# Two-stream transformer layers: gated recurrence, then attention, with modulation and feed-forward parts

A Trainium2 kernel in Tile, and a series of changes to it. Each change is traced through the code, then its result is given.

The kernel runs a latent stream of 512 tokens and a context stream of 256 tokens through a gated linear recurrence layer, an attention layer and their feed-forward parts. Each weight block, apart from the `ada` blocks and `w2`, is loaded by DMA into `raw` and split into `hi` and `lo`; `gemm_a` or `gemm_b` then accumulates products of the split weights and split activations in PSUM. Phases are Python generators that `merge` interleaves at a given ratio, so the order in which code is traced decides what precedes what. Most large SBUF tiles share 63 `u` slots, which `Plan` assigns from each tile's first and last use. Tile derives the semaphores between engines from the tiles that each instruction reads and writes.

## The inputs

The reference program's inputs, by name, type and shape:

~~~text
x: float32 [1, 512, 1024]
c: float32 [1, 1024]
ctx: float32 [1, 256, 1024]
c_ctx: float32 [1024]
ada_w: float32 [2, 1024, 6144]
ada_b: float32 [2, 6144]
norm_g: float32 [2, 4, 1024]
rec_w_in: float32 [1, 1024, 4128]
rec_w_out: float32 [1, 1024, 1024]
rec_lb_logits: float32 [2, 2, 512]
rec_w_g2: float32 [1, 2, 16, 256]
rec_b_g2: float32 [1, 2, 256]
rec_gn_a: float32 [1, 128]
rec_gn_b: float32 [1, 128]
att_w_qkv: float32 [1, 1024, 1536]
att_w_o: float32 [1, 1024, 1024]
att_sink: float32 [1, 16]
ffn_w_in: float32 [2, 1024, 5632]
ffn_w_out: float32 [2, 2816, 1024]
~~~

## The kernel

This version passes the check below. Parts that the changes do not touch are left out, as marked.

~~~python
from contextlib import ExitStack
import numpy as np
import concourse.bass as bass
import concourse.tile as tile
from concourse import mybir
from concourse._compat import with_exitstack
from concourse.tile_scheduler_rust import get_on_chip_tiles_read_by_instruction as tiles_read
from concourse.tile_scheduler_rust import get_on_chip_tiles_written_by_instruction as tiles_written
F32 = mybir.dt.float32
F32R = mybir.dt.float32r
U8 = mybir.dt.uint8
AF = mybir.ActivationFunctionType
ALU = mybir.AluOpType
AX = mybir.AxisListType
PSUM = bass.MemoryType.PSUM
P = 128
KD = 8
NT_L, NT_C = 512, 256
CH = 64
HID = 22
EPS = 1e-6
VEC = {}
# ... lines 23 to 26 left out
VEC_W = _o
class Stream:
    def __init__(self, name, nt):
        self.name = name
        self.nt = nt
        self.r = 512 // nt
        self.ntile = KD // self.r
        self.ntok = nt // P
        self.nch = nt // CH
        self.np = nt // P
@with_exitstack
def block_kernel(ctx, tc, plan, xT, cT, vecs, w2, cst, atm, rope, ada, rec_a, rec_v, rec_g, rec_o, qk_w, v_w, wo_w, ff_in, ff_out, out):
    nc = tc.nc
    mm = nc.tensor.matmul
    base = ctx.enter_context(tc.tile_pool(name="base", bufs=1))
    wp = ctx.enter_context(tc.tile_pool(name="wp", bufs=1))
    up = ctx.enter_context(tc.tile_pool(name="up", bufs=1))
    state = {"pools": [], "n": 0}
    def uid(s):
        state["n"] += 1
        return f"{s}{state['n']}"
    def slot(pool, cls, shape, dt, name):
        n = plan.take(cls)
        return pool.tile(shape, dt, name=plan.name(cls, n, uid(name)), tag=f"{cls}{plan.slot(cls, n)}", bufs=1)
    def ut(shape, dt=F32, name="u"):
        return slot(up, "u", shape, dt, name)
    hpool = {}
    def ht(shape, name):
        if hpool.get("n", 0) > 0:
            hpool["n"] -= 1
            return slot(hpool["p"], "h", shape, F32R, name)
        return ut(shape, F32R, name=name)
    NH2 = SLOTS["h"]
    HS = (slice(0, 256), slice(256, 512))
    SPL = 6
    DV, DY = True, False
    WB = 3
    WS = 2
    NX = 5
    NP = 12
    def sm(w, name="sm"):
        return slot(base, f"sm{w}_", [P, w], F32, name)
    V = base.tile([P, VEC_W], F32, name="vecs_sb")
    nc.sync.dma_start(out=V, in_=vecs)
    ident = base.tile([P, 128], F32, name="ident")
    nc.sync.dma_start(out=ident, in_=cst[:, 0:128])
    ones = base.tile([P, 1], F32, name="ones")
    nc.vector.memset(ones, 1.0)
    epsc = base.tile([P, 1], F32, name="epsc")
    nc.vector.memset(epsc, EPS)
    def vec(n, a=None, b=None):
        s, e = VEC[n]
        if a is None:
            return V[:, s:e]
        return V[:, s + a : s + b]
    SL, SC = Stream("l", NT_L), Stream("c", NT_C)
    def load_x(st, src):
        ts = []
        for i in range(st.ntile):
            t = ut([P, st.r, st.nt], name="x" + st.name)
            nc.sync.dma_start(out=t, in_=src[:, i * st.r : (i + 1) * st.r, :])
            ts.append(t)
        return ts
    def ch(tiles, st, k):
        return tiles[k // st.r][:, k % st.r, :]
    cfg = {"hi": "p", "lo": "d", "n": 0, "pri": 0, "evp": 150, "ll": False}
    def wload(src, n):
        with ExitStack() as es:
            if cfg["pri"]:
                es.enter_context(tc.high_priority(offset=cfg["pri"]))
            raw = wp.tile([P, 1024], F32, name=uid("raw"), tag="raw", bufs=WB + 1)
            nc.sync.dma_start(out=raw[:, :n], in_=src)
            hi = wp.tile([P, 1024], F32R, name=uid("whi"), tag="whi", bufs=WB)
            lo = wp.tile([P, 1024], F32R, name=uid("wlo"), tag="wlo", bufs=WB)
            q = cfg["n"]
            cfg["n"] += 1
            if cfg["hi"][q % len(cfg["hi"])] == "p":
                nc.gpsimd.tensor_scalar(hi[:, :n], raw[:, :n], 1.0, 0.0, ALU.mult, ALU.add)
            else:
                nc.scalar.copy(hi[:, :n], raw[:, :n])
            (nc.gpsimd if cfg["lo"][q % len(cfg["lo"])] == "p" else nc.vector).tensor_sub(
                lo[:, :n], raw[:, :n], hi[:, :n].bitcast(F32))
        return hi, lo
    def whold(src, n=1024):
        out_ = []
        with ExitStack() as es:
            if cfg["pri"]:
                es.enter_context(tc.high_priority(offset=cfg["pri"]))
            raw = wp.tile([P, 1024], F32, name=uid("raw"), tag="raw", bufs=WB + 1)
# ... lines 116 to 128 left out
        return out_
    def wparts(src, n, key, hold):
        if hold is None:
            return [wload(src, n) + (n // 128,)]
        if key not in hold:
            hold[key] = [(hi, lo, min(4, (n - 512 * i) // 128)) for i, (hi, lo) in enumerate(whold(src, n))]
        return hold[key]
    def gemm_a(ps, wparts, ahi, alo, st, sl=slice(None)):
        acc3(ps, wparts, [(ch(ahi, st, k)[:, sl], ch(alo, st, k)[:, sl]) for k in range(sum(w[2] for w in wparts))])
    def acc3(ps_, wparts, act):
        ws = [(hi[:, j * 128 : (j + 1) * 128], lo[:, j * 128 : (j + 1) * 128]) for hi, lo, nk in wparts for j in range(nk)]
        q = []
# ... lines 141 to 144 left out
        for i, (a, b) in enumerate(q):
            mm(ps_, a, b, start=(i == 0), stop=(i == len(q) - 1))
    def gemm_b(ps, whalves, ahi, alo, st, tt):
        t = slice(tt * 128, (tt + 1) * 128)
        kp = KD // len(whalves)
        for k in range(KD):
# ... lines 151 to 154 left out
            mm(ps, ah, lo[:, s], start=False, stop=False)
            mm(ps, al, hi[:, s], start=False, stop=(k == KD - 1))
    pmm = ctx.enter_context(tc.tile_pool(name="pmm", bufs=1, space=PSUM))
    PB = {"mm": 2, "tr": 2, "o": 1, "kv": 3}
    PC = {"mm": "", "tr": "", "o": "", "kv": ""}
    def ps(tag, shape=(P, 512)):
        c = PC[tag]
        if c in SLOTS:
            return slot(pmm, c, list(shape), F32, "ps_" + tag)
        return pmm.tile(list(shape), F32, name=uid("ps_" + tag), tag=tag, bufs=PB[tag])
    rr = {"tags": ["mm"], "i": 0}
    lane = {}
    def follow(key, ins):
        if key is not None:
            k = (key, str(ins.ins.engine))
            if k in lane:
                tc.add_manual_dep(ins.ins, lane[k], mybir.DependencyInfo(mybir.DependencyClass.NoSync,
# ... lines 172 to 174 left out
    def psg():
        t = rr["tags"][rr["i"] % len(rr["tags"])]
        rr["i"] += 1
        return ps(t)
    s32 = base.tile([P, KD, 62], F32, name="s32")
    nc.vector.memset(s32, 0.0)
    nc.scalar.activation(s32[:, :, 30:32], vec("c").rearrange("p (k j) -> p k j", j=2), AF.Silu)
    adat = ["mm"]
    arx = [lambda: ut([P, 512], name="ar") if SLOTS["ar"] == 0 else slot(up, "ar", [P, 512], F32, "ar")]
    def ada_gen(l, parts, dst, hfs=(0, 1)):
        for part in parts:
            if part not in dst:
                dst[part] = base.tile([P, 2, 8], F32, name=uid("ada"), tag="ada", bufs=14)
        prods = [(part, hf) for hf in hfs for part in parts]
        n = len(prods)
        if n == 0:
            return
        r = ps(adat[0])
        for i, (part, hf) in enumerate(prods):
            for q in range(4):
                for j in range(2):
                    raw = arx[0]()
                    nc.sync.dma_start(out=raw, in_=ada[l, part * 2 + hf, q, :, j * 512 : (j + 1) * 512])
                    k = 2 * q + j
                    g = k % 4
                    mm(r[32 * g : 32 * g + 32, :], s32[:, k, 30 - 2 * i : 62 - 2 * i], raw,
                       start=(i == 0 and k < 4), stop=(i == n - 1 and k >= 4), tile_position=(0, 32 * g))
                yield
        rs = ut([P, 512], name="adr")
        nc.scalar.copy(rs, r)
        tr = ps("tr")
        for t in range(4):
            nc.tensor.transpose(tr[:, t * 128 : (t + 1) * 128], rs[:, t * 128 : (t + 1) * 128], ident)
        red = ut([P, 4, 32], name="ared")
        nc.vector.tensor_reduce(red, tr.rearrange("p (t g r) -> p t r g", t=4, r=32), AX.X, ALU.add)
        for i, (part, hf) in enumerate(prods):
            cc = l * 48 + part * 8 + hf * 4
            nc.vector.tensor_add(dst[part][:, :, hf * 4 : hf * 4 + 4], red[:, :, 2 * i : 2 * i + 2].rearrange("p t r -> p r t"),
                                 vec("adab", cc, cc + 4).unsqueeze(1).to_broadcast([P, 2, 4]))
        yield
    def ng(l, i):
        return vec("ng", (l * 4 + i) * 8, (l * 4 + i) * 8 + 8)
    def scale_vec(a, g, plus_one, o=None, hfs=(0, 1)):
        o = o or base.tile([P, 2, 8], F32, name=uid("gv"), tag="ada", bufs=14)
        for hf in [slice(4 * h, 4 * h + 4) for h in hfs]:
            g_ = g[:, hf].unsqueeze(1).to_broadcast([P, 2, 4])
            if plus_one:
                nc.vector.scalar_tensor_tensor(o[:, :, hf], a[:, :, hf], 1.0, g_, ALU.add, ALU.mult)
            else:
                nc.vector.tensor_mul(o[:, :, hf], a[:, :, hf], g_)
        return o
    class Acc:
        def __init__(self, st, dve=False):
            self.st = st
            self.t = [None, None]
            self.seen = [set(), set()]
            self.n = 0
            self.dve = dve
            self.extra = []
        def add(self, src, sl, sv=None, own=False):
            if own:
                t = ut([P, self.st.r, self.st.nt], name="sq")
# ... lines 237 to 248 left out
            new = {(t_, r) for t_ in range(sl.start, sl.stop, P) for r in (range(self.st.r) if sv is None else (sv,))}
            if not new & self.seen[i]:
                self.seen[i] |= new
                nc.scalar.activation(d, src, AF.Square)
# ... lines 253 to 257 left out
    def rstd_bc(acc, sl):
        st = acc.st
        n = (sl.stop - sl.start) // P
        with ExitStack() as es:
            if 0:
                es.enter_context(tc.high_priority(offset=0))
            pst = ps("tr")
            for i in range(n):
                t0 = sl.start + i * 128
                src = [t[:, r, t0 : t0 + 128] for t, s_ in zip(acc.t, acc.seen) for r in range(st.r) if (t0, r) in s_]
                src += [t[:, r, t0 - a.start : t0 - a.start + 128] for t, a in acc.extra if a.start <= t0 < a.stop
                        for r in range(t.shape[1])]
                for q, v in enumerate(src):
                    mm(pst[:, i : i + 1], v, ones, start=(q == 0), stop=(q == len(src) - 1))
            sd = sm(4, "sd")
            nc.scalar.activation(sd[:, :n], pst[:, :n], AF.Sqrt, bias=epsc, scale=1.0 / 1024.0)
            rs = sm(4, "rs")
            nc.vector.reciprocal(rs[:, :n], sd[:, :n])
            bc = ps("tr")
            for i in range(n):
                mm(bc[:, i * 128 : (i + 1) * 128], rs[:, i : i + 1].to_broadcast([P, P]), ident, start=True, stop=True)
        return bc[:, : n * P].unsqueeze(1).to_broadcast([P, st.r, n * P])
    def preload_sqrt():
        d = sm(4, "pre")
        tc.keep_in_program_order(nc.scalar.activation(d[:, 0:1], ones, AF.Sqrt))
    def full(st):
        return slice(0, st.nt)
    def sumsq(tiles, st):
        a = Acc(st)
        for t in tiles:
            a.add(t, full(st))
        return a
    def norm_mod(tiles, acc, G, sh, j, u, sl, st=None):
        if acc is not None:
            st = acc.st
            bc = rstd_bc(acc, sl)
            yield
        late = []
        key = uid("nm") if 1 else None
        def low(i, t):
            if acc is None and 0:
                follow(key, nc.vector.tensor_sub(u[1][i][:, :, sl], t, u[0][i][:, :, sl].bitcast(F32)))
                return
            for r in range(st.r):
                k = i * st.r + r
                follow(key, nc.vector.scalar_tensor_tensor(u[1][i][:, r, sl], t[:, r, :], sh[:, j, k : k + 1],
                                                           u[0][i][:, r, sl].bitcast(F32), ALU.add, ALU.subtract))
        for i in range(st.ntile):
            t = ut([P, st.r, st.nt], name="nt")[:, :, sl] if acc is not None else tiles[i][:, :, sl]
            for r in range(st.r):
                k = i * st.r + r
                g_ = G[:, j, k : k + 1]
                if acc is not None:
                    follow(key, nc.vector.scalar_tensor_tensor(t[:, r, :], tiles[i][:, r, sl], g_, bc[:, r, :],
                                                               ALU.mult, ALU.mult))
                elif 0:
                    nc.scalar.activation(t[:, r, :], t[:, r, :], AF.Identity, bias=sh[:, j, k : k + 1], scale=g_)
                    continue
                else:
                    follow(key, nc.vector.tensor_scalar(t[:, r, :], t[:, r, :], g_, None, ALU.mult))
                nc.scalar.activation(u[0][i][:, r, sl], t[:, r, :], AF.Identity, bias=sh[:, j, k : k + 1])
            if acc is None and 0:
                nc.scalar.copy(u[0][i][:, :, sl], t)
            late.append((i, t))
            if len(late) > 1:
                low(*late.pop(0))
            yield
        for v_ in late:
            low(*v_)
        yield
    def residual(tiles, ys, yacc, gg, j, xacc, sl, pat=""):
        st = yacc.st
        bc = rstd_bc(yacc, sl)
        key = uid("res") if 1 else None
        yield
        for i in range(st.ntile):
            y = ys[i][:, :, sl]
            p_ = pat and pat[i] == "p"
            if p_:
                for r in range(st.r):
                    k = i * st.r + r
                    follow(key, nc.vector.scalar_tensor_tensor(y[:, r, :], y[:, r, :], gg[:, j, k : k + 1], bc[:, r, :],
                                                               ALU.mult, ALU.mult))
                follow(key, nc.gpsimd.tensor_add(tiles[i][:, :, sl], tiles[i][:, :, sl], y))
            else:
                follow(key, nc.vector.tensor_mul(y, y, bc))
            for r in range(0 if p_ else st.r):
                k = i * st.r + r
                follow(key, nc.vector.scalar_tensor_tensor(tiles[i][:, r, sl], y[:, r, :], gg[:, j, k : k + 1],
                                                    tiles[i][:, r, sl], ALU.mult, ALU.add))
            if xacc is not None:
                xacc.add(tiles[i][:, :, sl], sl, None, i >= st.ntile - 0)
            yield
    def new_u(st, alloc=None):
        return tuple([(alloc or ut)([P, st.r, st.nt], F32R, name="u" + n_) for _ in range(st.ntile)] for n_ in "hl")
    def evac_y(st, m, p_, ys, yacc, sl):
        with tc.high_priority(offset=cfg["evp"]):
            nc.scalar.copy(ch(ys, st, m)[:, sl], p_)
            yacc.add(p_, sl, m % st.r, m >= KD - 0)
    def new_ys(st, name="y"):
        return [ut([P, st.r, st.nt], name=name) for _ in range(st.ntile)]
    def proj_out(st, src, nparts, a, ys, yacc, ms, sl):
        n = sl.stop - sl.start
        for m in ms:
            parts = []
            for q in range(nparts):
                s_, w = src(m, q)
                hi, lo = wload(s_, w)
                parts.append((hi, lo, w // 128))
            p_ = psg()[:, :n]
            gemm_a(p_, parts, a[0], a[1], st, sl)
            evac_y(st, m, p_, ys, yacc, sl)
            yield
    def new_h(st, n=HID):
        return tuple([ht([P, st.r, st.nt], name="h" + n_) for _ in range(n // st.r)] for n_ in "hl")
    def ffn_in(st, l, u, h, ms, sl, m0=0, hold=None, keep=()):
        n = sl.stop - sl.start
        for m in ms:
            pg = []
            for q in range(2):
                w = wparts(ff_in[l, m, q], 1024, (m, q), hold if (m, q) in keep else None)
                p_ = psg()[:, :n]
                gemm_a(p_, w, u[0], u[1], st, sl)
                pg.append(p_)
                if q == 0:
                    yield
            s = ut([P, st.nt], name="fs")[:, :n]
            with tc.high_priority(offset=cfg["evp"]):
                nc.scalar.activation(s, pg[0], AF.Silu)
                nc.vector.tensor_mul(s, s, pg[1])
            hh = ch(h[0], st, m - m0)[:, sl]
            nc.scalar.copy(hh, s)
            nc.vector.tensor_sub(ch(h[1], st, m - m0)[:, sl], s, hh.bitcast(F32))
            yield
    def out_part(l, h, k0, nk, ys, yacc, ms, sl, first, last, hold=None, keep=()):
        n = sl.stop - sl.start
        for m in ms:
            parts = []
            for a in range(0, nk, 8):
                b = min(nk, a + 8)
                parts += wparts(ff_out[l, m, :, (k0 + a) * 128 : (k0 + b) * 128], (b - a) * 128, (m, a),
                                hold if m in keep else None)
            p_ = psg()[:, :n]
            gemm_a(p_, parts, h[0], h[1], SL, sl)
            y = ys[m][:, 0, sl]
            with tc.high_priority(offset=150):
# ... lines 404 to 407 left out
                if last:
                    yacc.add(y, sl, 0, m >= KD - 0)
            yield
    def ffn_src(l):
        def src(m, q):
            a, b = (0, 1024, 2048, 2816)[q : q + 2]
            return ff_out[l, m, :, a:b], b - a
        return src
    def ffn_out(st, l, h, ys, yacc, ms, sl):
        return proj_out(st, ffn_src(l), 3, h, ys, yacc, ms, sl)
    def engines(ph):
        cfg["pri"] = {}.get(ph, 200)
        cfg["ll"] = ph in []
        cfg["hi"], cfg["lo"] = {'co': ['a', 'ddp'], 'rb': ['p', 'ddp'], 'ci': ['a', 'd'], 'kv': ['a', 'ddp'], 'wo': ['pa', 'd'], 'l0': ['a', 'd'], 'f1': ['a', 'd'], 'lo2': ['p', 'dp'], 'kw': ['a', 'd']}.get(ph, ("p", "d"))
    def drain(*gens):
        for g in gens:
            for _ in g:
                pass
    def seq(*gens):
        for g in gens:
            yield from g
    def call(f):
        f()
        yield
    def merge(main, side, ratio):
        acc = 0.0
        for _ in main:
            acc += ratio
            while acc >= 1.0:
                acc -= 1.0
                next(side, None)
            yield
        yield from side
    lbm, lb, oml = (base.tile([P, 8], F32, name=n) for n in ("lbm", "lb", "oml"))
    e0, e1 = base.tile([P, 8], F32, name="lbe0"), base.tile([P, 8], F32, name="lbe1")
    nc.vector.tensor_max(lbm, vec("lb0"), vec("lb1"))
    nc.vector.tensor_sub(e0, vec("lb0"), lbm)
    nc.vector.tensor_sub(e1, vec("lb1"), lbm)
    nc.scalar.activation(e0, e0, AF.Exp)
    nc.scalar.activation(e1, e1, AF.Exp)
    nc.vector.tensor_add(e1, e0, e1)
    nc.vector.reciprocal(e1, e1)
    nc.vector.tensor_mul(lb, e0, e1)
    nc.vector.tensor_scalar(oml, lb, -1.0, 1.0, ALU.mult, ALU.add)
    V0 = ExitStack()
    gp = V0.enter_context(tc.tile_pool(name="gp", bufs=1))
    nx = [NX]
    def xt(shape, dt, name):
        if nx[0] > 0:
            nx[0] -= 1
            return gp.tile(shape, dt, name=uid(name), tag="ux", bufs=NX)
        return ut(shape, dt, name=name)
    FC, FL = full(SC), full(SL)
    ada0 = {}
    G1 = None
    uc = new_u(SC)
    if 0:
        arx[0] = lambda: gp.tile([P, 512], F32, name=uid("ar"), tag="ux", bufs=NX)
    ul = new_u(SL, xt)
    xl0, xl0n = [], []
    def pre_lat():
        xl0.extend(load_x(SL, xT))
        a_ = sumsq(xl0, SL)
        yield
# ... lines 472 to 480 left out
    XE = 0
# ... lines 482 to 505 left out
    C = gp.tile([P, 520 + 128], F32, name="cst_sb")
    nc.sync.dma_start(out=C, in_=cst[:, 128:])
    smask = C[:, 0:520]
    mk = gp.tile([P, 128], U8, name="mk_sb")
    nc.vector.tensor_copy(mk, C[:, 520:648])
    w2s = gp.tile([32, 512], F32, name="w2_sb")
    nc.sync.dma_start(out=w2s, in_=w2)
    drain(norm_mod(xcn, None, G1, ada0[0], 1, uc, FC, st=SC))
    def norm_lat0():
        if XE == 0:
            yield from pre_lat()
        if 1:
            yield from norm_mod(xl0n, None, G1, ada0[0], 0, ul, FL, st=SL)
        else:
            yield from norm_mod(xl0, xl0n[0], G1, ada0[0], 0, ul, FL)
    def v8(t, st):
        return t.rearrange("p r (c i) -> p (r c) i", i=CH)
    def b65(t):
        return t.rearrange("p (c i) -> p c i", i=65)
    NG = 4
    gpad = [gp.tile([P, 520], F32, name=f"gpad{i}") for i in range(NG)]
# ... lines 527 to 529 left out
    H = (slice(0, 64), slice(64, 128))
    ALLP = slice(0, P)
# ... lines 532 to 534 left out
    def proj_one(st, idx, u):
        hi, lo = wload(rec_a[idx], 1024)
        p_ = psg()[:, : st.nt]
        gemm_a(p_, [(hi, lo, KD)], u[0], u[1], st)
        return p_
# ... lines 540 to 643 left out
    def decay(bx, d, rows):
        b3 = b65(bx)
        mid = b3[rows, :, 32:33].to_broadcast([rows.stop - rows.start, 8, CH])
        if d == 0:
            return b3[rows, :, 1:65], mid
        return mid, b3[rows, :, 0:64]
    def edge(bx, d, rows, DL, BM):
        b3 = b65(bx)
        a = (DL, BM) if d == 0 else (BM, DL)
        nc.gpsimd.tensor_sub(a[0][rows], b3[rows, :, 64:65], b3[rows, :, 32:33])
        nc.gpsimd.tensor_copy(a[1][rows], b3[rows, :, 32:33])
    def flat8(t, st, i):
        return t[:, i * st.r : (i + 1) * st.r, :].rearrange("p r c -> p (r c)").unsqueeze(2)
    def scan_gate():
        bx = gp.tile([P, 520], F32, name=uid("bx"), tag="bx", bufs=2)
        g = gpad[gi[0] % NG]
        nc.vector.tensor_tensor_scan(bx, smask, g, 0.0, ALU.mult, ALU.add)
        gi[0] += 1
        return bx
    def trans_a(st, d, DL, BM):
        n = st.nch
        e = base.tile([P, n, 4], F32, name=uid("ex"), tag=f"exA{st.name}", bufs=2)
# ... lines 666 to 678 left out
    def kT_of(kd, st, tt):
        tr = ps("tr")
        for h in range(4):
            nc.tensor.transpose(tr[:, h * 128 : (h + 1) * 128], ch(kd, st, h)[:, tt * 128 : (tt + 1) * 128], ident)
        k_ = ut([P, 512], name="kT")
        nc.scalar.copy(k_, tr)
        return k_
# ... lines 686 to 701 left out
    def new_t():
        return gp.tile([P, 4, CH], F32, name=uid("T"), tag="T", bufs=6)
    def run_o(o, ops, hs):
        for i in range(2):
            for s in range(2):
                if i < len(ops[s]):
                    a, b = ops[s][i]
                    mm(o[64 * s : 64 * s + 64, hs], a, b, start=(i == 0), stop=(i == len(ops[s]) - 1))
    def o_stats(o, ss):
        sq = ut([P, 512], name="osq")
        nc.scalar.activation(sq, o, AF.Square)
        nc.vector.tensor_reduce(ss, sq.rearrange("p (h v) -> p h v", h=4), AX.X, ALU.add)
    def o_rstd(st, ss):
        nc.scalar.activation(ss, ss, AF.Sqrt, bias=epsc, scale=1.0 / 128.0)
        rs = base.tile([P, st.ntok, 4], F32, name=uid("ors"), tag=f"ors{st.name}", bufs=2)
        nc.vector.reciprocal(rs, ss)
        return rs
    def gla_a(st):
# ... lines 720 to 724 left out
        T = [None] * npair
        ob = [None] * npair
        ss = base.tile([P, npair, 4], F32, name=uid("oss"), tag=f"oss{st.name}", bufs=2)
        for d in (1, 0):
            qd, kd = [], []
            DL = base.tile([P, 4, n], F32, name=uid("dl"), tag=f"dlA{st.name}", bufs=2)
            BM = base.tile([P, 4, n], F32, name=uid("bm"), tag=f"bmA{st.name}", bufs=2)
# ... lines 732 to 745 left out
            for i in range(nt4):
# ... lines 747 to 749 left out
                E = ut([P, st.r, st.nt], name="E")
# ... lines 751 to 762 left out
            R = carry.get(("A", d), (None,))[0]
            for tt in range(npair) if d == 0 else range(npair - 1, -1, -1):
# ... lines 765 to 772 left out
                S = [None, None]
                for s in (0, 1) if d == 0 else (1, 0):
# ... lines 775 to 778 left out
                    if not (is_l and c == (n - 1 if d == 0 else 0)):
                        kv3 = kv_of(kT, f.vA, c)
                        R = ut([P, 4, 128], name="R")
# ... lines 782 to 819 left out
    def gk(st):
        return "gk" + st.name if st.name in 'l' else None
    def gla_b_feat(st):
# ... lines 823 to 825 left out
        DL = base.tile([P, 4, n], F32, name=uid("dl"), tag=f"dlB{st.name}")
        BM = base.tile([P, 4, n], F32, name=uid("bm"), tag=f"bmB{st.name}")
# ... lines 828 to 836 left out
        for i in range(nt4):
# ... lines 838 to 847 left out
            for r in range(st.r):
                h = i * st.r + r
                hp = H[h % 2]
                for d in range(2):
                    E = ut([P, st.nt], name="exB")[hp]
# ... lines 853 to 860 left out
        e = base.tile([P, n, 4], F32, name=uid("ex"), tag=f"exB{st.name}")
# ... lines 862 to 865 left out
        if "B" in carry:
            D = carry["B"][1]
# ... lines 868 to 875 left out
    def gla_b(st):
# ... lines 877 to 882 left out
        ss = base.tile([P, npair, 4], F32, name=uid("oss"), tag=f"oss{st.name}", bufs=2)
        Rf, Rb = carry["B"][0] if "B" in carry else (None, None)
        S = [ut([P, 4, 128], name="SB") for _ in range(n)]
        def eb(c, r):
            return e[r, c, :].unsqueeze(2).to_broadcast([64, 4, 128])
# ... lines 888 to 905 left out
        for tt in range(npair):
            T = [new_t(), new_t()]
# ... lines 908 to 963 left out
    def rec_out(st, y, ys, yacc):
        gn = vec("gn")
        for m in range(KD):
            raw = wp.tile([P, 1024], F32, name=uid("raw"), tag="raw", bufs=WB + 1)
            nc.sync.dma_start(out=raw, in_=rec_o[m])
            hi = wp.tile([P, 1024], F32R, name=uid("whi"), tag="whi", bufs=WB)
            lo = wp.tile([P, 1024], F32R, name=uid("wlo"), tag="wlo", bufs=WB)
# ... lines 971 to 981 left out
    def setpri(v):
        cfg["pri"] = v
        return iter(())
    def settags(v):
        rr["tags"] = v
        return iter(())
    def late(f):
        yield from f()
    cfg["pri"] = 0
    SH = 0
    zside = iter(())
    if SH:
        order = [(s, h) for s in [2, 0, 1] for h in range(4)]
        n1 = 8
        ga, rest = rec_group_a2(3, norm_lat0(), order, n1)
        drain(seq(ga, rec_v_group(SC, 0, uc)))
    else:
        rest = iter(())
# ... lines 1000 to 1003 left out
        cfg["pri"] = 200
        drain(merge(seq(ga, rec_v_group(SC, 0, uc)), norm_lat0(), 0.7))
    rr["tags"] = ["mm"]
    engines("rb")
    rr["tags"] = ['mm']
    drain(merge(seq(rest, rec_group_b(SC, uc), rec_v_group(SC, 1, uc), rec_group_g(SC, uc)), seq(gla_a(SC), gla_b_feat(SC)), 2.8))
    engines("la")
    adat[0] = 'kv'
    rr["tags"] = ['mm', 'mm', 'kv']
    ycs, yoc, yac = new_u(SC), new_ys(SC), Acc(SC)
    drain(merge(merge(seq(rec_v_group(SL, 0, ul)) if SH else seq(rec_group_a(SL, ul), rec_v_group(SL, 0, ul)), ada_gen(0, (2, 4, 3, 5), ada0), 1.8),
                seq(gla_b(SC), gate_y(SC, 0, ycs), gate_y(SC, 1, ycs), rec_out(SC, ycs, yoc, yac)), 2.0))
    gg1 = scale_vec(ada0[2], ng(0, 1), False)
    G2 = scale_vec(ada0[4], ng(0, 2), True)
    gg2 = scale_vec(ada0[5], ng(0, 3), False)
    uc2 = new_u(SC)
    def ctx_mid():
        nonlocal xc
        xc = load_x(SC, cT)
        xa = Acc(SC, DV)
        yield from residual(xc, yoc, yac, gg1, 1, xa, FC, {'ln1': 'pppppppp', 'lw1': 'dpdpdpdp', 'lw0': 'pdddpddd', 'la0': 'dpdpdpdd', 'la1': 'dpdpdpdd', 'ln0': 'dddpdddp', 'cm': 'pdddpddd', 'lm': 'dddpdddp'}.get("cm", ""))
        yield from norm_mod(xc, xa, G2, ada0[3], 1, uc2, FC)
    ada1 = {}
    side = {"a": lambda: seq(gla_a(SL), gla_b_feat(SL), ctx_mid()),
            "b": lambda: seq(gla_a(SL), ctx_mid(), gla_b_feat(SL)),
            "c": lambda: seq(merge(gla_a(SL), ctx_mid(), 0.3), gla_b_feat(SL)),
            "d": lambda: seq(ctx_mid(), gla_a(SL), gla_b_feat(SL))}["c"]()
    engines("lb")
    rr["tags"] = ['mm']
    main_ = seq(rec_group_b(SL, ul), rec_v_group(SL, 1, ul), rec_group_g(SL, ul))
    if 0 == 0:
        drain(merge(main_, side, 3.6))
    else:
        drain(merge(merge(main_, side, 3.6), ada_gen(1, (0, 1, 2, 3, 4, 5)[:0], ada1), 1.5))
    yls, yol, yal = new_u(SL), new_ys(SL), Acc(SL)
    hc = new_h(SC)
    engines("ci")
    rr["tags"] = ["mm", "mm", "kv"]
    drain(merge(ffn_in(SC, 0, uc2, hc, range(HID), FC), seq(gla_b(SL), gate_y(SL, 0, yls), gate_y(SL, 1, yls)), 0.8))
    engines("ro")
    drain(rec_out(SL, yls, yol, yal))
    V0.close()
    H2 = ExitStack()
    hpool["p"], hpool["n"] = H2.enter_context(tc.tile_pool(name="h2", bufs=1)), NH2
    yc2, ya2 = new_ys(SC), Acc(SC)
    u2 = []
    xl = None
    xla = Acc(SL, DV)
    def lat_mid():
        nonlocal xl
        xl = load_x(SL, xT)
        yield from residual(xl, yol, yal, gg1, 0, xla, FL, {'ln1': 'pppppppp', 'lw1': 'dpdpdpdp', 'lw0': 'pdddpddd', 'la0': 'dpdpdpdd', 'la1': 'dpdpdpdd', 'ln0': 'dddpdddp', 'cm': 'pdddpddd', 'lm': 'dddpdddp'}.get("lm", ""))
        u2.extend(new_u(SL))
        yield from norm_mod(xl, xla, G2, ada0[3], 0, u2, FL)
    engines("co")
    drain(merge(ffn_out(SC, 0, hc, yc2, ya2, range(KD), FC), lat_mid(), 3.8))
    rr["tags"] = ["mm", "mm", "kv", "kv", "kv"]
    xca = Acc(SC, DV)
    adat[0] = "o"
    GA = 13
    hl0 = new_h(SL, GA)
    side = seq(residual(xc, yc2, ya2, gg2, 1, xca, FC, {'ln1': 'pppppppp', 'lw1': 'dpdpdpdp', 'lw0': 'pdddpddd', 'la0': 'dpdpdpdd', 'la1': 'dpdpdpdd', 'ln0': 'dddpdddp', 'cm': 'pdddpddd', 'lm': 'dddpdddp'}.get("c2", "")), ada_gen(1, tuple([0, 1, 2, 3, 4]), ada1))
    yl2, yla2 = new_ys(SL), Acc(SL, DY)
    def lat_ffn0():
        nonlocal hl0
        yield from ffn_in(SL, 0, u2, hl0, range(GA), FL)
        yield from out_part(0, hl0, 0, GA, yl2, yla2, range(KD), FL, True, False)
        hl0 = new_h(SL, HID - GA)
        yield from ffn_in(SL, 0, u2, hl0, range(GA, HID), FL, GA)
        if 7 & 1:
            preload_sqrt()
    engines("l0")
    drain(merge(lat_ffn0(), side, 0.7))
    G1 = scale_vec(ada1[1], ng(1, 0), True)
    uc3 = new_u(SC)
    hold_o = {}
    po = lambda ms, sl: out_part(0, hl0, GA, HID - GA, yl2, yla2, ms, sl, False, True, hold_o, [5, 6])
    engines("lo")
    drain(merge(po(range(SPL), FL), norm_mod(xc, xca, G1, ada1[0], 1, uc3, FC), 1.0))
    KVW = {}
    def kv_weights():
        for idx in (8, 9):
            KVW[idx] = whold(qk_w[idx])
            yield
        KVW["v"] = []
        for q in range(2):
            KVW["v"] += whold(v_w[q])
            yield
    engines("kw")
    hpool["n"] = NH2
    kp = 2
    if kp == 0:
        drain(kv_weights(), po(range(SPL, KD), HS[0]))
    elif kp == 1:
        drain(po(range(SPL, KD), HS[0]), kv_weights())
    elif kp == 2:
        drain(merge(po(range(SPL, KD), HS[0]), kv_weights(), 1.5))
    engines("lo2")
    xla = Acc(SL, DV)
    u3 = new_u(SL)
    def lat_next(h):
        yield from residual(xl, yl2, yla2, gg2, 0, xla, HS[h], {'ln1': 'pppppppp', 'lw1': 'dpdpdpdp', 'lw0': 'pdddpddd', 'la0': 'dpdpdpdd', 'la1': 'dpdpdpdd', 'ln0': 'dddpdddp', 'cm': 'pdddpddd', 'lm': 'dddpdddp'}.get("ln%d" % h, ""))
        yield from norm_mod(xl, xla, G1, ada1[0], 0, u3, HS[h])
    if "kv" == "po0":
        drain(ada_gen(1, tuple([]), ada1))
    drain(merge(po(range(SPL, KD), HS[1]), lat_next(0), 6.0))
    if "kv" == "po":
        drain(ada_gen(1, tuple([]), ada1))
    RP = [ut([P, 512], name="rope") for _ in range(2)]
    for i in range(2):
        nc.sync.dma_start(out=RP[i], in_=rope[:, i, :])
    cosT, sinT = RP
    KCH, KCL = ([ut([P, 2, 256], F32R, name="KC") for _ in range(2)] for _ in range(2))
    KLH, KLL = ([ut([P, 512], F32R, name="KL") for _ in range(4)] for _ in range(2))
    VT2 = [ut([P, 2, 256], name="VT") for i in range(3)]
    VT = [VT2[i // 2][:, i % 2, :] for i in range(6)]
    def kcols(t, kv, c0, n):
        if c0 < 256:
            return (KCH, KCL)[t][kv // 2][:, kv % 2, c0 : c0 + n]
        return (KLH, KLL)[t][kv][:, c0 - 256 : c0 - 256 + n]
# ... lines 1124 to 1143 left out
    def qk_proj(idx, u, st, sl):
        w = [(hi, lo, 4) for hi, lo in KVW[idx]] if idx in KVW else [wload(qk_w[idx], 1024) + (KD,)]
        p_ = psg()[:, : sl.stop - sl.start]
        gemm_a(p_, w, u[0], u[1], st, sl)
        return p_
    def v_proj(st, u, tts, t0):
        for tt in tts:
            p_ = psg()[:, :256]
            gemm_b(p_, KVW["v"], u[0], u[1], st, tt)
            nc.scalar.copy(VT[t0 + tt], p_)
            yield
# ... lines 1155 to 1162 left out
    def kv_lat(h):
        for m in range(2):
            y = roped(qk_proj(8 + m, u3, SL, HS[h]), HS[h])
            k_stack(y, m, 256 + HS[h].start, 256)
            yield
        yield from v_proj(SL, u3, (2 * h, 2 * h + 1), 2)
    QS = {}
# ... lines 1170 to 1188 left out
    ap_ = P1.enter_context(tc.tile_pool(name="att", bufs=1))
    AM = ap_.tile([P, 640 + 512], F32, name="atm_sb")
    nc.sync.dma_start(out=AM, in_=atm)
    drain(q_lat(range(4)))
    OT = [tuple([ut([P, 2, 256], F32R, name="O" + n_) for _ in range(4)] for n_ in "hl") for _ in range(2)]
    def att(b, kv):
# ... lines 1195 to 1210 left out
        for g in range(4):
            q = QS[kv * 4 + g][:, b * 128 : (b + 1) * 128]
            pt_ = ap_.tile([P, 640], F32, name=uid("P"), tag="P", bufs=NP)
# ... lines 1214 to 1241 left out
        for g in range(4):
# ... lines 1243 to 1245 left out
            else:
                (nc.gpsimd if e_ == "p" else nc.vector).tensor_scalar(Ps[g][:, :nk], Ps[g][:, :nk], rd[:, g : g + 1], 0.0, ALU.mult, ALU.add)
        yield "a"
        o = ps("o")
        for j, kt in enumerate(ktiles):
            tr = ps("tr")
            for g in range(4):
                nc.tensor.transpose(tr[:, g * 128 : (g + 1) * 128], Ps[g][:, j * 128 : (j + 1) * 128], ident)
# ... lines 1254 to 1258 left out
            for i in range(2):
                mm(o[64 * i : 64 * i + 64, :256], VT[kt][:, kv * 64 : kv * 64 + 64], t_[:, 256 * i : 256 * i + 256],
                   start=(j == 0), stop=(j == len(ktiles) - 1))
            yield
# ... lines 1263 to 1268 left out
    def piped(units, depth):
        live = []
        for u_ in units:
            g_ = att(*u_)
            for t in g_:
                yield
                if t == "a":
                    break
            live.append(g_)
            if len(live) > depth:
                yield from live.pop(0)
        yield from seq(*live)
    AD = 0
    rr["tags"] = ["mm"]
    if "kv" == "q":
        drain(ada_gen(1, tuple([]), ada1))
    engines("at")
    drain(merge(piped([(b, kv) for kv in (0, 1) for b in (0, 1)], AD), q_lat(range(4, 8)), 0.09))
    drain(piped([(b, kv) for kv in (2, 3) for b in (0, 1)], AD))
    yw, ywa, xla1 = new_ys(SL), Acc(SL, DY), Acc(SL, DV)
    hold_w = {}
    def wo(h):
        for m in range(KD):
            p_ = psg()[:, :256]
            gemm_a(p_, wparts(wo_w[m], 1024, m, hold_w if m in [0, 1] else None), OT[h][0], OT[h][1], SC)
            evac_y(SL, m, p_, yw, ywa, HS[h])
            yield
    u4 = []
    gg1 = scale_vec(ada1[2], ng(1, 1), False)
    G2 = scale_vec(ada1[4], ng(1, 2), True)
    def lat_next2(h):
        yield from residual(xl, yw, ywa, gg1, 0, xla1, HS[h], {'ln1': 'pppppppp', 'lw1': 'dpdpdpdp', 'lw0': 'pdddpddd', 'la0': 'dpdpdpdd', 'la1': 'dpdpdpdd', 'ln0': 'dddpdddp', 'cm': 'pdddpddd', 'lm': 'dddpdddp'}.get("lw%d" % h, ""))
        if not u4:
            u4.extend(new_u(SL))
        yield from norm_mod(xl, xla1, G2, ada1[3], 0, u4, HS[h])
    drain(merge(piped([(b, kv) for kv in range(4) for b in (2, 3)], AD), wo(0), 0.09))
    if 7 & 4:
        preload_sqrt()
    engines("wo")
    drain(merge(wo(1), lat_next2(0), 2.5))
    adat[0] = 'o'
    drain(ada_gen(1, tuple([5]), ada1))
    gg2b = scale_vec(ada1[5], ng(1, 3), False)
    P1.close()
    rr["tags"] = ["mm", "mm", "kv", "kv", "kv"]
    H3 = ctx.enter_context(tc.tile_pool(name="h2b", bufs=1))
    hpool["p"], hpool["n"] = H3, NH2
    GB = 13
    hl1 = new_h(SL, GB)
    N0 = 5
    engines("f1")
    hold_f = {}
    kf = [(m, q) for m in range(2) for q in range(2)]
    drain(merge(seq(ffn_in(SL, 1, u4, hl1, range(N0), HS[0], 0, hold_f, kf),
                    ffn_in(SL, 1, u4, hl1, range(N0), HS[1], 0, hold_f, kf)), lat_next2(1), 2.2))
    yf, yfa = new_ys(SL), Acc(SL, DY)
    drain(ffn_in(SL, 1, u4, hl1, range(N0, GB), FL), out_part(1, hl1, 0, GB, yf, yfa, range(KD), FL, True, False))
    hl2 = new_h(SL, HID - GB)
    drain(ffn_in(SL, 1, u4, hl2, range(GB, HID), FL, GB))
    if 7 & 2:
        preload_sqrt()
    hold_p = {}
    pf = lambda ms, sl: out_part(1, hl2, GB, HID - GB, yf, yfa, ms, sl, False, True, hold_p, [])
    engines("fo")
    SPT = 5
    drain(pf(range(SPT), FL), pf(range(SPT, KD), HS[0]))
    def last(h):
        for i, _ in enumerate(residual(xl, yf, yfa, gg2b, 0, None, HS[h], {'ln1': 'pppppppp', 'lw1': 'dpdpdpdp', 'lw0': 'pdddpddd', 'la0': 'dpdpdpdd', 'la1': 'dpdpdpdd', 'ln0': 'dddpdddp', 'cm': 'pdddpddd', 'lm': 'dddpdddp'}.get("la%d" % h, ""))):
            if i > 0:
                nc.sync.dma_start(out=out[:, i - 1, HS[h]], in_=xl[i - 1][:, 0, HS[h]])
            yield
    drain(merge(pf(range(SPT, KD), HS[1]), last(0), 3.0))
    drain(last(1))
_OUT_SHAPE = (P, KD, NT_L)
def _layout(inp):
    f = lambda n: np.ascontiguousarray(np.asarray(inp[n], dtype=np.float32))
    cols = lambda v: v.reshape(-1, P).T
    A = {}
    A["xT"] = f("x")[0].T.reshape(KD, P, NT_L).transpose(1, 0, 2)
    A["cT"] = f("ctx")[0].T.reshape(KD, P, NT_C).transpose(1, 0, 2)
    v = np.zeros((P, VEC_W), np.float32)
    def put(n, a):
        v[:, VEC[n][0] : VEC[n][1]] = a
    put("c", np.stack([cols(f("c")[0]), cols(f("c_ctx"))], axis=2).reshape(P, 16))
    put("adab", np.concatenate([cols(f("ada_b")[l]) for l in range(2)], axis=1))
    put("ng", cols(f("norm_g").reshape(-1)))
    lbl = f("rec_lb_logits")
    put("lb0", cols(lbl[0].reshape(-1)))
# ... lines 1357 to 1377 left out
    L = np.where(kj >= qi, 0.0, -1e30)
    R = np.where(kj <= qi, 0.0, -1e30)
# ... lines 1380 to 1389 left out
    A["rope"] = np.stack([np.tile(cos2, (2, 1)), np.tile(sin2, (2, 1))], axis=1).astype(np.float32)
# ... lines 1391 to 1416 left out
_INS = ["xT", "cT", "vecs", "w2", "cst", "atm", "rope", "ada", "rec_a", "rec_v", "rec_g", "rec_o", "qk_w", "v_w",
        "wo_w", "ff_in", "ff_out"]
SLOTS = {"u": 63, "ar": 0, "sm4_": 24, "sm8_": 6, "h": 13}
class Plan:
    def __init__(self, uses=None, first=None, order=None):
        self.n = {c: 0 for c in SLOTS}
        self.names = {c: {} for c in SLOTS}
        self.slots = None
        if uses is None:
            return
        span, done = {}, {}
        for i, (name, tiles) in enumerate(uses):
            for t in tiles:
                span.setdefault(t, [i, i])[1] = i
                done[t] = max(done.get(t, -1), order.get(name, -1) if order else i)
        self.slots = {}
        for c, size in SLOTS.items():
            free = [(-1, q) for q in range(size)]
            live = []
            got = {}
            for n, w in sorted(((n, w) for n, w in first.names[c].items() if w in span), key=lambda v: span[v[1]]):
                for e in [e for e in live if e[0] < span[w][0]]:
                    live.remove(e)
                    free.append(e[1:])
                assert free, (c, w)
                free.sort()
                q = free.pop(0)[1]
                live.append((span[w][1], done[w], q))
                got[n] = q
            self.slots[c] = got
    def take(self, c):
        self.n[c] += 1
        return self.n[c] - 1
    def name(self, c, n, w):
        self.names[c][n] = w
        return w
    def slot(self, c, n):
        return n % SLOTS[c] if self.slots is None else self.slots[c].get(n, 0)
class _Traced(Exception):
    pass
def kernel(**inputs):
# ... lines 1458 to 1461 left out
    def program(plan, trace_only=False):
        nc = _bacc.Bacc("TRN2", target_bir_lowering=False, num_devices=1)
        args = [nc.dram_tensor(f"in_{n}_dram", arr[n].shape, mybir.dt.from_np(arr[n].dtype), kind="ExternalInput").ap()
                for n in _INS]
        args.append(nc.dram_tensor("out_0_dram", _OUT_SHAPE, F32, kind="ExternalOutput").ap())
# ... lines 1467 to 1494 left out
~~~

## The check

Each version is built for the chip and then run in the instruction-level simulator with its race detector on. The run must end, and the outputs must be finite and agree with the reference within bounds. A version can fail by a data race (a PSUM bank conflict among them), a semaphore race, a deadlock, NaN or inf, wrong values, a read of memory that it has not written, or a refusal by the build. The simulator fills memory that was never written with NaN and refuses most reads of bytes that still belong to an earlier tile. Tile gives a tile its slot at its first write; tiles of one tag take their slots in the order in which the code first writes them, while other ready work may be reordered; a deadlock over slots is found when the kernel is built.

## Change 1, to the kernel above

~~~diff
--- before.py
+++ after.py
@@ -212,16 +212,40 @@
             nc.vector.tensor_add(dst[part][:, :, hf * 4 : hf * 4 + 4], red[:, :, 2 * i : 2 * i + 2].rearrange("p t r -> p r t"),
                                  vec("adab", cc, cc + 4).unsqueeze(1).to_broadcast([P, 2, 4]))
         yield
+    def ada_vec(l, parts, dst):
+        for part, js in parts:
+            d = dst[part] = base.tile([P, 2, 8], F32, name=uid("ada"), tag="ada", bufs=14)
+            for hf in range(2):
+                accs = [ut([P, 512], name="aacc") for _ in js]
+                for k in range(KD):
+                    raw = arx[0]()
+                    nc.sync.dma_start(out=raw, in_=ada[l, part * 2 + hf, k // 2, :, (k % 2) * 512 : (k % 2 + 1) * 512])
+                    for j, a in zip(js, accs):
+                        s_ = s32[:, k, 30 + j : 31 + j]
+                        if k == 0:
+                            nc.vector.tensor_scalar(a, raw, s_, None, ALU.mult)
+                        else:
+                            nc.vector.scalar_tensor_tensor(a, raw, s_, a, ALU.mult, ALU.add)
+                    yield
+                r = ps("o")
+                for i, a in enumerate(accs):
+                    for t in range(4):
+                        c = 4 * i + t
+                        mm(r[:, c : c + 1], a[:, t * 128 : (t + 1) * 128], ones, start=True, stop=True)
+                cc = l * 48 + part * 8 + hf * 4
+                for i, j in enumerate(js):
+                    nc.vector.tensor_add(d[:, j, hf * 4 : hf * 4 + 4], r[:, 4 * i : 4 * i + 4], vec("adab", cc, cc + 4))
+                yield
     def ng(l, i):
         return vec("ng", (l * 4 + i) * 8, (l * 4 + i) * 8 + 8)
-    def scale_vec(a, g, plus_one, o=None, hfs=(0, 1)):
+    def scale_vec(a, g, plus_one, o=None, hfs=(0, 1), nj=2):
         o = o or base.tile([P, 2, 8], F32, name=uid("gv"), tag="ada", bufs=14)
         for hf in [slice(4 * h, 4 * h + 4) for h in hfs]:
-            g_ = g[:, hf].unsqueeze(1).to_broadcast([P, 2, 4])
+            g_ = g[:, hf].unsqueeze(1).to_broadcast([P, nj, 4])
             if plus_one:
-                nc.vector.scalar_tensor_tensor(o[:, :, hf], a[:, :, hf], 1.0, g_, ALU.add, ALU.mult)
+                nc.vector.scalar_tensor_tensor(o[:, :nj, hf], a[:, :nj, hf], 1.0, g_, ALU.add, ALU.mult)
             else:
-                nc.vector.tensor_mul(o[:, :, hf], a[:, :, hf], g_)
+                nc.vector.tensor_mul(o[:, :nj, hf], a[:, :nj, hf], g_)
         return o
     class Acc:
         def __init__(self, st, dve=False):
@@ -1062,7 +1086,7 @@
     adat[0] = "o"
     GA = 13
     hl0 = new_h(SL, GA)
-    side = seq(residual(xc, yc2, ya2, gg2, 1, xca, FC, {'ln1': 'pppppppp', 'lw1': 'dpdpdpdp', 'lw0': 'pdddpddd', 'la0': 'dpdpdpdd', 'la1': 'dpdpdpdd', 'ln0': 'dddpdddp', 'cm': 'pdddpddd', 'lm': 'dddpdddp'}.get("c2", "")), ada_gen(1, tuple([0, 1, 2, 3, 4]), ada1))
+    side = seq(residual(xc, yc2, ya2, gg2, 1, xca, FC, {'ln1': 'pppppppp', 'lw1': 'dpdpdpdp', 'lw0': 'pdddpddd', 'la0': 'dpdpdpdd', 'la1': 'dpdpdpdd', 'ln0': 'dddpdddp', 'cm': 'pdddpddd', 'lm': 'dddpdddp'}.get("c2", "")), ada_vec(1, [(0, (0, 1)), (1, (0, 1))] + [(i, (0,)) for i in (2, 3, 4, 5)], ada1))
     yl2, yla2 = new_ys(SL), Acc(SL, DY)
     def lat_ffn0():
         nonlocal hl0
@@ -1294,8 +1318,8 @@
             evac_y(SL, m, p_, yw, ywa, HS[h])
             yield
     u4 = []
-    gg1 = scale_vec(ada1[2], ng(1, 1), False)
-    G2 = scale_vec(ada1[4], ng(1, 2), True)
+    gg1 = scale_vec(ada1[2], ng(1, 1), False, nj=1)
+    G2 = scale_vec(ada1[4], ng(1, 2), True, nj=1)
     def lat_next2(h):
         yield from residual(xl, yw, ywa, gg1, 0, xla1, HS[h], {'ln1': 'pppppppp', 'lw1': 'dpdpdpdp', 'lw0': 'pdddpddd', 'la0': 'dpdpdpdd', 'la1': 'dpdpdpdd', 'ln0': 'dddpdddp', 'cm': 'pdddpddd', 'lm': 'dddpdddp'}.get("lw%d" % h, ""))
         if not u4:
@@ -1307,8 +1331,7 @@
     engines("wo")
     drain(merge(wo(1), lat_next2(0), 2.5))
     adat[0] = 'o'
-    drain(ada_gen(1, tuple([5]), ada1))
-    gg2b = scale_vec(ada1[5], ng(1, 3), False)
+    gg2b = scale_vec(ada1[5], ng(1, 3), False, nj=1)
     P1.close()
     rr["tags"] = ["mm", "mm", "kv", "kv", "kv"]
     H3 = ctx.enter_context(tc.tile_pool(name="h2b", bufs=1))
~~~

For the second layer's modulation vectors it replaces the `ada_gen` calls with `ada_vec`, which accumulates on the Vector engine, fills only column 0 of parts 2 to 5, and pairs with `nj=1` in `scale_vec`. Two things are to be checked: whether every column of `ada1` that is read later has been written, and whether the `aacc` and `ar` tiles fit the 63 `u` slots alongside the tiles then live.

`ada_vec` is given js `(0, 1)` for parts 0 and 1 and `(0,)` for parts 2 to 5, and it writes `d[:, j, hf * 4 : hf * 4 + 4]` for each j and both hf. `G1` keeps nj=2 and reads part 1, which has both columns. `ada1[0]` is indexed with 1 for the context and 0 for the latents. The scale vectors of parts 2, 4 and 5 read `a[:, :nj, hf]` with nj=1, and their users, like those of `ada1[3]`, pass column 0. `merge` ends in `yield from side`, so all writes are traced before `G1`. Every column read has a writer.

A `u` slot is held from a tile's first use to its last. The fullest stretch with `aacc` tiles live is the second `ffn_in` of `lat_ffn0`: `xl` 8, `u2` 16, `xc` 4, `yl2` 8 and 18 new `hl0` tiles make 54. Two entries of `xca.t`, one `fs`, two `aacc` and one `ar` bring 60. The 13 `u` tiles of the first `hl0` were last read in `out_part`. Sixty fit in 63.

Verdict: it passes the check.

Result: the version passed the check.

## Change 2, on top of change 1

~~~diff
--- before.py
+++ after.py
@@ -1097,7 +1097,7 @@
         if 7 & 1:
             preload_sqrt()
     engines("l0")
-    drain(merge(lat_ffn0(), side, 0.7))
+    drain(merge(lat_ffn0(), side, 2.5))
     G1 = scale_vec(ada1[1], ng(1, 0), True)
     uc3 = new_u(SC)
     hold_o = {}
@@ -1318,8 +1318,8 @@
             evac_y(SL, m, p_, yw, ywa, HS[h])
             yield
     u4 = []
-    gg1 = scale_vec(ada1[2], ng(1, 1), False, nj=1)
-    G2 = scale_vec(ada1[4], ng(1, 2), True, nj=1)
+    gg1 = scale_vec(ada1[2], ng(1, 1), False)
+    G2 = scale_vec(ada1[4], ng(1, 2), True)
     def lat_next2(h):
         yield from residual(xl, yw, ywa, gg1, 0, xla1, HS[h], {'ln1': 'pppppppp', 'lw1': 'dpdpdpdp', 'lw0': 'pdddpddd', 'la0': 'dpdpdpdd', 'la1': 'dpdpdpdd', 'ln0': 'dddpdddp', 'cm': 'pdddpddd', 'lm': 'dddpdddp'}.get("lw%d" % h, ""))
         if not u4:
~~~

It raises the ratio at which `side` is merged into `lat_ffn0` from 0.7 to 2.5 and drops `nj=1` from the `scale_vec` calls that make the second `gg1` and `G2`. Two things are to be checked: whether the tiles live together under the new interleaving fit the 63 `u` slots, and whether every column of `ada1[2]` and `ada1[4]` that `scale_vec` reads has been written.

`side` has 5 residual steps and 12 × 9 = 108 steps of `ada_vec`; `lat_ffn0` yields 52 times. When the second `ffn_in` begins, 34 × 2.5 = 85 side steps are traced, so `ada_vec` is in part 4 with one `aacc`. The tiles are `xl` 8, `u2` 16, `xc` 4, `yl2` 8, `hl0` 18, `xca` 2, `fs`, `aacc` and `ar`: 59 of 63. The slots suffice.

For parts 2 and 4 `ada_vec` gets js `(0,)`, so `d[:, j, hf * 4 : hf * 4 + 4]` is written for j = 0 alone. Nothing else writes these tiles. `gg1 = scale_vec(ada1[2], ng(1, 1), False)` now takes nj=2, and its `tensor_mul` reads `a[:, :nj, hf]`: column 0 is written, column 1 is not. The simulator refuses that read.

`G2` has the same fault on `ada1[4]`, but `gg1` stands first and its part is finished earlier. On a chip no value used would change, because `residual` and `norm_mod` take only column 0 of `gg1` and `G2`.

Verdict: it reads memory that it has not written, or goes out of bounds.

Result: the version read memory that it had not written, or went out of bounds.

~~~text
RuntimeError: Attempt to read data for sbuf tensor ada1591_8862 (id: 1301) accessed memory that's partially uninitialized
~~~

## Change 3, to the kernel above

~~~diff
--- before.py
+++ after.py
@@ -1046,14 +1046,13 @@
     H2 = ExitStack()
     hpool["p"], hpool["n"] = H2.enter_context(tc.tile_pool(name="h2", bufs=1)), NH2
     yc2, ya2 = new_ys(SC), Acc(SC)
-    u2 = []
+    u2 = new_u(SL)
     xl = None
     xla = Acc(SL, DV)
     def lat_mid():
         nonlocal xl
         xl = load_x(SL, xT)
         yield from residual(xl, yol, yal, gg1, 0, xla, FL, {'ln1': 'pppppppp', 'lw1': 'dpdpdpdp', 'lw0': 'pdddpddd', 'la0': 'dpdpdpdd', 'la1': 'dpdpdpdd', 'ln0': 'dddpdddp', 'cm': 'pdddpddd', 'lm': 'dddpdddp'}.get("lm", ""))
-        u2.extend(new_u(SL))
         yield from norm_mod(xl, xla, G2, ada0[3], 0, u2, FL)
     engines("co")
     drain(merge(ffn_out(SC, 0, hc, yc2, ya2, range(KD), FC), lat_mid(), 3.8))
@@ -1293,13 +1292,11 @@
             gemm_a(p_, wparts(wo_w[m], 1024, m, hold_w if m in [0, 1] else None), OT[h][0], OT[h][1], SC)
             evac_y(SL, m, p_, yw, ywa, HS[h])
             yield
-    u4 = []
+    u4 = new_u(SL)
     gg1 = scale_vec(ada1[2], ng(1, 1), False)
     G2 = scale_vec(ada1[4], ng(1, 2), True)
     def lat_next2(h):
         yield from residual(xl, yw, ywa, gg1, 0, xla1, HS[h], {'ln1': 'pppppppp', 'lw1': 'dpdpdpdp', 'lw0': 'pdddpddd', 'la0': 'dpdpdpdd', 'la1': 'dpdpdpdd', 'ln0': 'dddpdddp', 'cm': 'pdddpddd', 'lm': 'dddpdddp'}.get("lw%d" % h, ""))
-        if not u4:
-            u4.extend(new_u(SL))
         yield from norm_mod(xl, xla1, G2, ada1[3], 0, u4, HS[h])
     drain(merge(piped([(b, kv) for kv in range(4) for b in (2, 3)], AD), wo(0), 0.09))
     if 7 & 4:
~~~

It creates `u2` and `u4` by calling `new_u(SL)` where the names are first bound, instead of extending empty lists inside `lat_mid` and `lat_next2`. Two things are to be checked: whether `Plan` gives the `u` tiles slots by their uses, whatever the order of the `take` calls, and whether each reader of `u2` and `u4` indexes the tuple to the same tiles as the list.

`slot` calls `plan.take(cls)` for a number n and stores the tile's name under it. `Plan` then sorts the names by `span[v[1]]`, which runs from the first to the last position in `uses`, and records `got[n] = q`. Once slots are planned, the number serves only as a key. Calling `new_u(SL)` sooner renumbers 16 tiles and those taken between the new place and the old, but each span still opens at the first write in `norm_mod`: `nc.scalar.activation(u[0][i][:, r, sl], ...)` for a high tile and the `scalar_tensor_tensor` of `low` for a low one. Tile also gives a slot at the first write, so the early call occupies none of the 63 slots.

`new_u` returns a tuple of two lists of eight tiles, high then low. Extending an empty list with that tuple gave a list of the same two lists. `norm_mod` indexes `u[0][i]` and `u[1][i]`, and `ffn_in` passes `u[0]` and `u[1]` to `gemm_a`, so both forms name the same tiles. The removed test `if not u4` kept one set for both calls of `lat_next2`; a single binding before them also gives both halves one set.

Verdict: it passes the check.

Result: the version passed the check.

## Change 4, to the kernel above

~~~diff
--- before.py
+++ after.py
@@ -375,9 +375,9 @@
         for m in ms:
             pg = []
             for q in range(2):
-                w = wparts(ff_in[l, m, q], 1024, (m, q), hold if (m, q) in keep else None)
+                hi, lo = wload(ff_in[l, m, q], 1024)
                 p_ = psg()[:, :n]
-                gemm_a(p_, w, u[0], u[1], st, sl)
+                gemm_a(p_, [(hi, lo, KD)], u[0], u[1], st, sl)
                 pg.append(p_)
                 if q == 0:
                     yield
~~~

In `ffn_in` it loads every weight block with `wload`, so the arguments `hold` and `keep` no longer have any effect and the `HS[1]` pass loads its blocks again. Two things are to be checked: whether `(hi, lo, KD)` gives `gemm_a` the same products as the parts from `wparts`, and whether the `raw`, `whi` and `wlo` slots can always be freed while `lat_next2(1)` is interleaved.

Without a hold, `wparts` returned `[wload(src, n) + (n // 128,)]`, and 1024 // 128 is 8, which is `KD`. For the four kept blocks it returned parts of 4 and 4. `acc3` lists `hi[:, j * 128 : (j + 1) * 128]` part by part, so both forms give eight blocks in the same order, paired with `ch(ahi, st, k)` for k from 0 to 7. The `HS[1]` pass reloads the same `ff_in[l, m, q]`. The products are the same.

`raw` has 4 slots and `whi` and `wlo` have 3 each. A pair is read only by the `gemm_a` of its own step, so a split waits for the matmuls three loads earlier, and a DMA into `raw` for the split four loads earlier. `lat_next2(1)` takes none of these tags. Its 9 + 10 = 19 steps are all traced after nine main yields, since 9 × 2.2 = 19.8, while the `HS[0]` pass has ten. The `HS[1]` matmuls therefore follow their `u4` writes, and `Silu` and `tensor_mul` free each PSUM pair. Every wait points to earlier code, so each slot is freed.

Verdict: it passes the check.

Result: the version passed the check.

## Change 5, on top of change 1

~~~diff
--- before.py
+++ after.py
@@ -1097,7 +1097,7 @@
         if 7 & 1:
             preload_sqrt()
     engines("l0")
-    drain(merge(lat_ffn0(), side, 0.7))
+    drain(merge(lat_ffn0(), side, 2.5))
     G1 = scale_vec(ada1[1], ng(1, 0), True)
     uc3 = new_u(SC)
     hold_o = {}
~~~

It raises the ratio at which `side`, which holds the context residual and `ada_vec`, is merged into `lat_ffn0` from 0.7 to 2.5. Two things are to be checked: whether the `aacc` and `ar` tiles fit the 63 `u` slots beside the `hl0` and `yl2` tiles live at the same time, and whether every wait for a `u` or PSUM `o` slot can be met in the new instruction order.

`residual` on the context gives 5 steps and `ada_vec` gives 12 × 9 = 108, against 26 + 8 + 18 = 52 yields of `lat_ffn0`. Two `aacc` tiles exist only for parts 0 and 1, within the first 41 steps, during the first `ffn_in`. There `xl` 8, `u2` 16, `xc` 4, `hl0` at most 13, two of `xca`, `fs`, two `aacc` and one `ar` make at most 47. The second `ffn_in` starts after 34 × 2.5 = 85 side steps, with one `aacc`: 8 + 16 + 4 + 8 + 18, two of `xca`, `fs`, `aacc` and `ar` make 59. Both fit in 63.

`r = ps("o")` has one buffer, and no yield stands between it and the `tensor_add` that reads it last. `psg` uses only `mm` and `kv` here and `rstd_bc` uses `tr`. Each group thus waits for the previous group's adds, which need that group's own matmuls and an `ada` slot; every first-layer `ada` tile except `gg2`, which holds one of the 14 slots, is last read before `ada_vec` starts. `Plan` reuses a `u` slot only after its owner's last position in `uses`. All waits point backward, and `ada_vec` and `lat_ffn0` read nothing of each other.

Verdict: it passes the check.

Result: the version passed the check.

## Change 6, to the kernel above

~~~diff
--- before.py
+++ after.py
@@ -418,7 +418,7 @@
     def engines(ph):
         cfg["pri"] = {}.get(ph, 200)
         cfg["ll"] = ph in []
-        cfg["hi"], cfg["lo"] = {'co': ['a', 'ddp'], 'rb': ['p', 'ddp'], 'ci': ['a', 'd'], 'kv': ['a', 'ddp'], 'wo': ['pa', 'd'], 'l0': ['a', 'd'], 'f1': ['a', 'd'], 'lo2': ['p', 'dp'], 'kw': ['a', 'd']}.get(ph, ("p", "d"))
+        cfg["hi"], cfg["lo"] = {'co': ['a', 'ddp'], 'rb': ['p', 'ddp'], 'ci': ['a', 'd'], 'kv': ['a', 'ddp'], 'wo': ['pa', 'd'], 'l0': ['pa', 'd'], 'lo2': ['p', 'dp'], 'kw': ['a', 'd']}.get(ph, ("p", "d"))
     def drain(*gens):
         for g in gens:
             for _ in g:
~~~

It alternates the `hi` copy between GpSimd and ScalarE in phase `l0`, and removes the `f1` entry so that this phase takes the default, GpSimd for `hi` and VectorE for `lo`. Two things are to be checked: whether `hi` plus `lo` still represents `raw` when GpSimd writes `hi`, and whether GpSimd's order leaves no cycle between `whi` slots and the `tensor_add` in `residual`.

`wload` on GpSimd runs `nc.gpsimd.tensor_scalar(hi[:, :n], raw[:, :n], 1.0, 0.0, ALU.mult, ALU.add)`, which stores `raw` in F32R. The `tensor_sub` then reads the stored bits through `hi[:, :n].bitcast(F32)` and writes their difference from `raw` to `lo`. Whatever the writing engine rounds away lands in `lo`. Both tiles are in SBUF; what the Trainium skill's "GPSIMD Engine Reference" denies that engine is access to PSUM. The split holds.

In `l0` the pattern is `.get("c2", "")`, so `residual` issues no GpSimd add of `y`. In `f1`, `dpdpdpdp` gives four. Each add reads `xl` and a `y` made from `yw` and `bc`, all fixed by `wo` and `rstd_bc`; none reads `whi`. A `hi` write of `wload` waits for the matmuls three loads earlier. `HS[0]` matmuls read the half of `u4` finished in phase `wo`, so they need none of these adds. `HS[1]` matmuls come after the adds through `norm_mod`; the 19 steps of `lat_next2(1)` are traced within nine main yields. A `hi` freed by them follows the adds too, so no circle closes.

Verdict: it passes the check.

Result: the version passed the check.
